# Rework of the kernel's tail: late expert rows split between the tensor and vector engines, the final norm reordered, value shares and weight copies rescheduled

A Trainium2 kernel in raw Bass, reviewed for correctness before it was run.

## The reference

~~~python
import jax, jax.numpy as jnp
from jax import lax
import numpy as np
D_MODEL = 2048
BATCH = 1
SEQ = 256
DEPTH = 1
MIX_WIDTH = D_MODEL
POOL_WIDTH = MIX_WIDTH // 2
POOL_WINDOWS = (2, 4, 8, 16)
POOL_GROUP = POOL_WIDTH // len(POOL_WINDOWS)
FOX_WIDTH = MIX_WIDTH - POOL_WIDTH
FOX_HEADS = 8
FOX_HEAD_DIM = FOX_WIDTH // FOX_HEADS
Q_BLOCK = 128
IN_COLS = POOL_WIDTH + 3 * FOX_WIDTH + FOX_HEADS
N_MEM = 256
XATTN_HEADS = 4
XATTN_HEAD_DIM = D_MODEL // XATTN_HEADS
PEER_HEADS = 8
PEER_KEYS = 128
PEER_EXPERTS = PEER_KEYS * PEER_KEYS
PEER_QUERY_DIM = 256
PEER_HALF = PEER_QUERY_DIM // 2
PEER_TOPK = 16
PEER_TOKEN_CHUNK = 128
EPS = 1e-6
kernel_name = "hymba_pool_fox_peer_layer"
def rms_norm(x, g):
    xf = x.astype(jnp.float32)
    y = xf * lax.rsqrt(jnp.mean(xf * xf, axis=-1, keepdims=True) + EPS)
    return (y * g.astype(jnp.float32)).astype(x.dtype)
def causal_window_mean(x, w):
    S = x.shape[1]
    cs = jnp.pad(jnp.cumsum(x.astype(jnp.float32), axis=1), ((0, 0), (1, 0), (0, 0)))
    upper = cs[:, 1:]
    lower = jnp.pad(cs, ((0, 0), (w - 1, 0), (0, 0)))[:, :S]
    count = jnp.minimum(jnp.arange(S) + 1, w).astype(jnp.float32)[None, :, None]
    return ((upper - lower) / count).astype(x.dtype)
def pool_mixer(a, pool_w, pool_scale):
    B, S, _ = a.shape
    groups = a.reshape(B, S, len(POOL_WINDOWS), POOL_GROUP)
    diffs = jnp.stack([causal_window_mean(groups[:, :, i], w) - groups[:, :, i]
                       for i, w in enumerate(POOL_WINDOWS)], axis=2)
    y = jnp.einsum('bsgc,gcd->bsgd', diffs, pool_w).reshape(B, S, POOL_WIDTH)
    return y * pool_scale
def forgetting_attention(q, k, v, f_logit):
    B, S, H, Dh = q.shape
    c = jnp.cumsum(jax.nn.log_sigmoid(f_logit.astype(jnp.float32)), axis=1).transpose(0, 2, 1)
    qh = q.transpose(0, 2, 1, 3) * (Dh ** -0.5)
    kh = k.transpose(0, 2, 1, 3)
    vh = v.transpose(0, 2, 1, 3)
    outs = []
    for start in range(0, S, Q_BLOCK):
        end = start + Q_BLOCK
        s = jnp.einsum('bhqd,bhkd->bhqk', qh[:, :, start:end], kh[:, :, :end]).astype(jnp.float32)
        s = s + c[:, :, start:end, None] - c[:, :, None, :end]
        causal = jnp.arange(end)[None, :] <= jnp.arange(start, end)[:, None]
        s = jnp.where(causal, s, -jnp.inf)
        p = jax.nn.softmax(s, axis=-1).astype(vh.dtype)
        outs.append(jnp.einsum('bhqk,bhkd->bhqd', p, vh[:, :, :end]))
    o = jnp.concatenate(outs, axis=2)
    return o.transpose(0, 2, 1, 3).reshape(B, S, H * Dh)
def memory_cross_attention(h, m, wq, wk, wv, wo):
    B, S, D = h.shape
    M = m.shape[1]
    q = (h @ wq).reshape(B, S, XATTN_HEADS, XATTN_HEAD_DIM)
    k = (m @ wk).reshape(B, M, XATTN_HEADS, XATTN_HEAD_DIM)
    v = (m @ wv).reshape(B, M, XATTN_HEADS, XATTN_HEAD_DIM)
    s = jnp.einsum('bshd,bmhd->bhsm', q, k).astype(jnp.float32) * (XATTN_HEAD_DIM ** -0.5)
    p = jax.nn.softmax(s, axis=-1).astype(v.dtype)
    o = jnp.einsum('bhsm,bmhd->bshd', p, v).reshape(B, S, D)
    return o @ wo
def peer_ffn(h, w_query, sub_keys, expert_u, expert_v):
    B, S, D = h.shape
    q = (h @ w_query).reshape(B, S, PEER_HEADS, 2, PEER_HALF)
    scores = jnp.einsum('bshcd,hckd->bshck', q, sub_keys).astype(jnp.float32)
    s_top, i_top = lax.top_k(scores, PEER_TOPK)
    cand = s_top[..., 0, :, None] + s_top[..., 1, None, :]
    cand_idx = i_top[..., 0, :, None] * PEER_KEYS + i_top[..., 1, None, :]
    cand = cand.reshape(B, S, PEER_HEADS, PEER_TOPK * PEER_TOPK)
    cand_idx = cand_idx.reshape(B, S, PEER_HEADS, PEER_TOPK * PEER_TOPK)
    best, pos = lax.top_k(cand, PEER_TOPK)
    expert_idx = jnp.take_along_axis(cand_idx, pos, axis=-1)
    gate = jax.nn.softmax(best, axis=-1).astype(h.dtype)
    T = B * S
    n_chunks = T // PEER_TOKEN_CHUNK
    K = PEER_HEADS * PEER_TOPK
    xs = h.reshape(n_chunks, PEER_TOKEN_CHUNK, D)
    idx = expert_idx.reshape(n_chunks, PEER_TOKEN_CHUNK, K)
    gs = gate.reshape(n_chunks, PEER_TOKEN_CHUNK, K)
    def chunk_fn(args):
        xc, ic, gc = args
        u = jnp.take(expert_u, ic, axis=0)
        act = jax.nn.gelu(jnp.einsum('ckd,cd->ck', u, xc), approximate=False)
        vv = jnp.take(expert_v, ic, axis=0)
        return jnp.einsum('ck,ckd->cd', gc * act, vv)
    out = lax.map(chunk_fn, (xs, idx, gs))
    return out.reshape(B, S, D)
def setup_inputs(seed: int = 0) -> dict:
    key = jax.random.key(seed)
    ks = jax.random.split(key, 24)
    n = jax.random.normal
    D = D_MODEL
    f32 = jnp.float32
    return {
        "x": n(ks[0], (BATCH, SEQ, D), f32),
        "mem": n(ks[1], (BATCH, N_MEM, D), f32),
        "mix_norm": 1.0 + 0.05 * n(ks[2], (DEPTH, D), f32),
        "w_in": n(ks[3], (DEPTH, D, IN_COLS), f32) * D ** -0.5,
        "b_forget": 3.0 + 0.1 * n(ks[4], (DEPTH, FOX_HEADS), f32),
        "pool_w": n(ks[5], (DEPTH, len(POOL_WINDOWS), POOL_GROUP, POOL_GROUP), f32) * POOL_GROUP ** -0.5,
        "pool_scale": 1.0 + 0.1 * n(ks[6], (DEPTH, POOL_WIDTH), f32),
        "w_out": n(ks[7], (DEPTH, MIX_WIDTH, D), f32) * MIX_WIDTH ** -0.5,
        "xattn_norm": 1.0 + 0.05 * n(ks[8], (DEPTH, D), f32),
        "mem_norm": 1.0 + 0.05 * n(ks[9], (DEPTH, D), f32),
        "xattn_wq": n(ks[10], (DEPTH, D, D), f32) * D ** -0.5,
        "xattn_wk": n(ks[11], (DEPTH, D, D), f32) * D ** -0.5,
        "xattn_wv": n(ks[12], (DEPTH, D, D), f32) * D ** -0.5,
        "xattn_wo": n(ks[13], (DEPTH, D, D), f32) * D ** -0.5,
        "peer_norm": 1.0 + 0.05 * n(ks[14], (DEPTH, D), f32),
        "peer_wq": n(ks[15], (DEPTH, D, PEER_HEADS * PEER_QUERY_DIM), f32) * D ** -0.5,
        "peer_sub_keys": n(ks[16], (DEPTH, PEER_HEADS, 2, PEER_KEYS, PEER_HALF), f32) * PEER_HALF ** -0.5,
        "peer_u": n(ks[17], (DEPTH, PEER_EXPERTS, D), f32) * D ** -0.5,
        "peer_v": n(ks[18], (DEPTH, PEER_EXPERTS, D), f32) * 0.3,
        "final_norm": 1.0 + 0.05 * n(ks[19], (D,), f32),
    }
def reference(x, mem, mix_norm, w_in, b_forget, pool_w, pool_scale, w_out,
              xattn_norm, mem_norm, xattn_wq, xattn_wk, xattn_wv, xattn_wo,
              peer_norm, peer_wq, peer_sub_keys, peer_u, peer_v, final_norm):
    B, S, _ = x.shape
    h = x
    for l in range(DEPTH):
        a = rms_norm(h, mix_norm[l])
        proj = a @ w_in[l]
        o0 = POOL_WIDTH
        a_pool = proj[..., :o0]
        q = proj[..., o0:o0 + FOX_WIDTH].reshape(B, S, FOX_HEADS, FOX_HEAD_DIM)
        k = proj[..., o0 + FOX_WIDTH:o0 + 2 * FOX_WIDTH].reshape(B, S, FOX_HEADS, FOX_HEAD_DIM)
        v = proj[..., o0 + 2 * FOX_WIDTH:o0 + 3 * FOX_WIDTH].reshape(B, S, FOX_HEADS, FOX_HEAD_DIM)
        f_logit = proj[..., o0 + 3 * FOX_WIDTH:] + b_forget[l]
        y_pool = pool_mixer(a_pool, pool_w[l], pool_scale[l])
        y_fox = forgetting_attention(q, k, v, f_logit)
        h = h + jnp.concatenate([y_pool, y_fox], axis=-1) @ w_out[l]
        m = rms_norm(mem, mem_norm[l])
        h = h + memory_cross_attention(rms_norm(h, xattn_norm[l]), m,
                                       xattn_wq[l], xattn_wk[l], xattn_wv[l], xattn_wo[l])
        h = h + peer_ffn(rms_norm(h, peer_norm[l]), peer_wq[l], peer_sub_keys[l], peer_u[l], peer_v[l])
    return rms_norm(h, final_norm)
_drawn_inputs = setup_inputs
def setup_inputs(seed=0):
    import zlib
    import numpy as np
    out = dict(_drawn_inputs(seed))
    spreads = {}
    factors = {'b_forget': 24.424, 'xattn_norm': 5.683, 'mem_norm': 4.429, 'peer_norm': 6.705}
    for name, (base, spread) in spreads.items():
        noise = np.random.default_rng([zlib.crc32(name.encode()), seed]).standard_normal(out[name].shape)
        drawn = base * np.exp(spread * noise) if base else spread * noise
        out[name] = __import__('jax').numpy.asarray(drawn.astype(out[name].dtype))
    for name, factor in factors.items():
        out[name] = (out[name] * factor).astype(out[name].dtype)
    return out
~~~

## The kernel before

This version passed the check below.

Parts that the change does not touch are left out, as marked.

~~~python
import concourse.bass as bass
from concourse import mybir
from contextlib import ExitStack
class Steps:
    def __init__(self, engine, semaphore, passed=None):
        self.engine, self.semaphore, self.passed, self.n = engine, semaphore, passed, 0
    def __call__(self, instruction, apart=False):
        instruction.then_inc(self.semaphore, 1)
        self.n, self.steps = self.n + 1, self.steps + 1
        self.engine.wait_ge(self.semaphore, self.n)
        if apart:
            self.engine.sem_inc(self.passed, 1)
    steps = 0
    def enter(self, i, per_turn):
        self.start, self.steps, self.per_turn = self.n, 0, per_turn
        self.n = i * per_turn + self.start
    def leave(self, turns):
        assert self.steps == self.per_turn, (self.steps, self.per_turn)
        self.n = self.start + turns * self.per_turn
def hybrid_layer(
    nc: bass.Bass, x, mem, mix_norm, w_in, b_forget, pool_w, pool_scale, w_out, xattn_norm, mem_norm,
    xattn_wq, xattn_wk, xattn_wv, xattn_wo, peer_norm, peer_wq, peer_sub_keys, peer_u, peer_v,
    final_norm, out,
):
    F32, F32R, BF16, U32 = mybir.dt.float32, mybir.dt.float32r, mybir.dt.bfloat16, mybir.dt.uint32
    ALU, ACT, AX = mybir.AluOpType, mybir.ActivationFunctionType, mybir.AxisListType
    P = 128
    S, D = x.shape[1], x.shape[2]
    TT = S // P
    KT = D // P
    PW = pool_scale.shape[1]
    FH = b_forget.shape[1]
    FD = (D - PW) // FH
    WINDOWS = (2, 4, 8, 16)
    GT = PW // len(WINDOWS) // P
    XH = 4
    XT = D // XH // P
    XSCALE, FSCALE = float(D // XH) ** -0.5, float(FD) ** -0.5
    PH = peer_sub_keys.shape[1]
    KEYS = peer_sub_keys.shape[3]
    TOP = 16
    EPS = 1e-6
    LOW, MASKED = -3.0e38, -1.0e30
    assert TT == 2 and FD == P and XT == 4 and KEYS == P and S == mem.shape[1]
    CW, KC = 512, 2
    CH = KT // KC
    RING = 4
    HALF = CH // 2
    CT = CW // P
    assert HALF == RING
    ITEMS = {}
# ... lines 52 to 55 left out
    LAST = at - 1
    T_IN = (PW + 2 * (D - PW)) // CW
    GROUPS = TT * PH
# ... lines 59 to 61 left out
    KB = 1024
# ... lines 63 to 77 left out
    SLOTS = 3 * RING
# ... lines 79 to 115 left out
    DENSE = 48
    WHOLE = 2
    FROM = KEYS - DENSE
    WB = 8
    BATCHES = P // WB
    HS = TOP * PH
# ... lines 122 to 124 left out
    VS = 4
# ... lines 126 to 138 left out
    NG = 4 * KT + PW // P
    gain_rows = put("gain_rows", [NG, P], F32)
    gains = put("gains", [P, NG], F32)
    G_MIX, G_MEM, G_X, G_PEER, G_POOL = 0, KT, 2 * KT, 3 * KT, 4 * KT
# ... lines 143 to 186 left out
    with ExitStack() as ctx:
        acc = ctx.enter_context(nc.psum_tensor("acc", [P, 2, 2, CW], F32))
        misc = ctx.enter_context(nc.psum_tensor("misc", [P, 4, CW], F32))
        def sem(name):
            return ctx.enter_context(nc.semaphore(name))
# ... lines 192 to 228 left out
        HW = CW // 2
        WKC = KC * CW // HW
        FIRST = ITEMS["peer"][0]
# ... lines 232 to 236 left out
        PAIRS = KT // 2
# ... lines 238 to 242 left out
        PC = CH * ITEMS["peer"][1]
        TILE0 = PH * TOP
        def v_slot(i):
            return v_parts[i // 2][:, i % 2, :]
        def u_index(n):
# ... lines 248 to 251 left out
        def u_before(n):
            return max((i for i in range(n) if u_index(i) == u_index(n)), default=None)
        def last_dot(slot):
            return max(n for n in range(GROUPS * TOP) if u_index(n) == slot)
        def scatters(p, k):
            if p < PH or k < 2:
                return range(0)
            if p < GROUPS - WHOLE:
                b = 3 * (p - PH) + (k - 8) // 3
                return range(b, b + 1) if k in (8, 11, 14) and b < BATCHES else range(0)
            b = BATCHES + 8 * (p - GROUPS + WHOLE)
            return range(b + (k - 2) * 8 // 14, b + (k - 1) * 8 // 14)
        def u_turn(n):
            return sum(u_index(i) == u_index(n) for i in range(n + 1))
        LATE = TILE0 - TOP
        def by_pe(m):
            return m >= LATE and m % 2 == 1
        def late_turn(m):
            return TILE0 + (m - LATE) // 2
        def added_before(m):
            return sum(not by_pe(i) for i in range(m))
        FIRST_V = 4
        def v_share(p):
            if p < 2:
                return range(0, FIRST_V * p)
            if p < PH:
                return range(FIRST_V + 6 * (p - 2), FIRST_V + 6 * (p - 1))
            at = FIRST_V + 6 * (PH - 2) + 11 * (p - PH)
            return range(at, min(at + 11, TILE0))
        def taken(p, k):
            n = len(v_share(p))
            return n if k >= TOP else sum(TOP * i + n < k * n for i in range(n))
        def late_slot(m):
            return (m + 4) % V2S
        def score_batch(b):
            return (b * HW, HW) if b < 2 else ((b - 1) * CW, CW)
        @block.sync
        def _(sp):
            def item(n, w, i, first=False, chunks=range(CH)):
                for j in chunks:
                    if not (first and j < RING):
                        sp.wait_ge((lo_even, lo_odd)[j % 2], n * HALF + (j // 2 - 1))
                    sp.dma_start(raw[:, j % RING, :, :],
                                 w[:, j * KC:(j + 1) * KC, bass.ts(i, CW)]).then_inc(raw_landed[j % RING], 16)
            for t in range(TT):
                sp.dma_start(h[:, t, :], x[0, t * P:(t + 1) * P, :]).then_inc(x_landed[t], 16)
            n0, _ = ITEMS["in"]
            item(n0, w_in_r, 0, first=True, chunks=range(1))
            for v, r in ((mix_norm, G_MIX), (mem_norm, G_MEM), (xattn_norm, G_X), (peer_norm, G_PEER), (pool_scale, G_POOL)):
                v2 = v.rearrange("o (k p) -> (o k) p", p=P)
# ... lines 302 to 342 left out
            for t in range(DENSE):
# ... lines 344 to 348 left out
                if t == 8:
                    sp.wait_ge(dot_done, GROUPS * TOP)
                    sp.dma_start(final_gain[:, :], final_norm.rearrange("(o d) -> o d", o=1).to_broadcast([P, D])).then_inc(fgain_landed, 16)
            for c in range(TT):
                for half in range(2):
                    sp.wait_ge((y_scaled, y_ready)[half], c + 1)
                    cols = slice(half * D // 2, (half + 1) * D // 2)
                    sp.dma_start(out[0, c * P:(c + 1) * P, cols], y_out[:, 1 - c, cols]).then_inc(out_landed, 16)
            sp.wait_ge(out_landed, 16 * 2 * TT)
        @block.gpsimd
        def _(pool):
# ... lines 360 to 402 left out
            def gather_v(n, slot, landed):
                last = FROM * KEYS - 1 if n // TOP < GROUPS - WHOLE else KEYS * KEYS - 1
                nc.gpsimd.indirect_dma_start(
                    out=v_slot(slot), out_offset=None, in_=v_rows,
                    in_offset=bass.IndirectOffsetOnAxis(ap=idx[:, n // TOP, n % TOP:n % TOP + 1], axis=0),
                    bounds_check=last, oob_is_err=False).then_inc(landed, 16)
            pool.wait_ge(routed, 1)
            pool.wait_ge(chunk_used, ITEMS["peer"][0] * CH)
            for k in range(TOP):
                gather_u(0, k)
            def first_values(n):
                if n >= VS:
                    pool.wait_ge(v_used, n - VS + 1)
                elif n == 2:
                    pool.wait_ge(peer_used, PC - CH)
# ... lines 418 to 430 left out
            for m in range(TILE0):
                slot = late_slot(m)
                if m >= V2S and by_pe(m - V2S):
                    pool.wait_ge(v_used, late_turn(m - V2S) + 1)
                elif m >= V2S:
                    pool.wait_ge(v_added, added_before(m - V2S + 1))
                elif slot < VS:
                    pool.wait_ge(v_used, TILE0 - VS + slot + 1)
                else:
                    pool.wait_ge(dot_done, GROUPS * TOP)
                gather_v(TILE0 + m, slot, late_landed[slot])
        @block.scalar
        def _(act):
            def high_parts(n, half, first=False, chunks=None):
                for j in chunks or range(half * HALF, half * HALF + HALF):
                    act.wait_ge(raw_landed[j % RING], n * (2 * 16) + 16 * (j // RING + 1))
                    if not first:
                        act.wait_ge(chunk_used, n * CH + (j - RING + 1))
                    nc.scalar.activation(w_hi[:, j % RING, :, :], raw[:, j % RING, :, :], ACT.Copy).then_inc(hi_done, 1)
            def square_sums(src, i, before, fresh=False):
                for t in range(TT):
                    if not fresh:
                        act.wait_ge(squares, before * TT + (t - 1))
                    nc.scalar.activation(junk[:, t, :], src(t), ACT.Square, accum_out=sq[:, t, bass.ds(i, 1)]).then_inc(squares, 1)
            def root(k):
                act.wait_ge(var_ready, k)
# ... lines 457 to 467 left out
            act.wait_ge(x_landed[1], 16)
            nc.scalar.activation(normed[:, 1, D // 2:], h[:, 1, D // 2:], ACT.Square, accum_out=sq[:, 1, 1:2]).then_inc(x_squared, 1)
            act.wait_ge(table_ready, 1)
            root(1)
# ... lines 472 to 539 left out
            for f in range(FH):
                if f == FH // 2:
                    high_parts(n0 + 1, 1)
                for t in range(TT):
                    part = foxs[:, f, t * P:(2 * t + 1) * P]
                    nc.scalar.activation(part, part, ACT.Exp, bias=fneg[:, f, t:t + 1], scale=FSCALE,
                                         accum_out=fsum[:, f, t:t + 1]).then_inc(fexp_done, 1)
            high_parts(n0 + 2, 0)
            high_parts(n0 + 2, 1)
# ... lines 549 to 575 left out
            def x_exps(i):
                q = i % 2
                for t in range(TT):
                    act.wait_ge(xneg_ready, i * TT + t + 1)
                    nc.scalar.activation(xp[:, i, t, :], misc[:, 2 * q + t, 0:S], ACT.Exp, bias=xneg[:, q, t:t + 1],
                                         scale=xfac[:, t:t + 1], accum_out=xsum[:, q, t:t + 1]).then_inc(xexp_done, 1)
            residual_items("out", t2_hi, G_X, PAIR0["h1"], 4)
            n0, items = ITEMS["q"]
# ... lines 584 to 600 left out
            def gate_exp(g):
                act.wait_ge(nbest_ready, g + 1)
                nc.scalar.activation(exps[:, :], best[:, :], ACT.Exp, bias=neg_best[:, 0:1],
                                     accum_out=exp_sum[:, 0:1]).then_inc(gexp_done, 1)
            def diagonals(ns):
                for n in ns:
                    act.wait_ge(wts_ready, n // TOP + 1)
                    if n >= 4:
                        act.wait_ge(v_used, n - 3)
                    nc.scalar.activation(diag[:, n % 4, :], ident[:, :], ACT.Copy,
                                         scale=low_wts[:, n // TOP, n % TOP:n % TOP + 1]).then_inc(diag_ready, 1)
            def late_diagonal(m):
                n = late_turn(m)
                act.wait_ge(v_used, n - 3)
                nc.scalar.activation(diag[:, n % 4, :], ident[:, :], ACT.Copy,
                                     scale=low_wts[:, PH + m // TOP, m % TOP:m % TOP + 1]).then_inc(diag_ready, 1)
            def weights_T(b):
                c, t = b // BATCHES, b % BATCHES * WB
                act.wait_ge(wT_done, b + 1)
                nc.scalar.activation(wT[c][:, :, t:t + WB], acc[:, 0, b % 2, 0:WB * DENSE].rearrange("p (t x) -> p x t", x=DENSE),
                                     ACT.Copy).then_inc(wT_copied, 1)
            def key_one_hots(b):
                t, q, rows = b % BATCHES * WB, b % 2, HS if b < BATCHES else HS - WHOLE * TOP
                act.wait_ge(lists_copied, b // BATCHES + 1)
                if b >= 2:
                    act.wait_ge(wT_done, b - 1)
# ... lines 627 to 631 left out
                nc.scalar.activation(hotA[0:rows, q, :, :], hotA[0:rows, q, :, :], ACT.Relu, scale=-2.0, bias=1.0).then_inc(key_hot, 1)
            def gelu(g, q, c):
                act.wait_ge(dots_summed, g + 1)
                nc.scalar.activation(acts[:, q, :], dot_sums[:, q, :], ACT.Gelu, scale=rstd[:, c:c + 1]).then_inc(gelu_done, 1)
            def period(p):
                share = v_share(p)
                for k in range(TOP):
                    diagonals(share[taken(p, k):taken(p, k + 1)])
                    if k == 2 and p in (PH, GROUPS - WHOLE):
                        key_one_hots(0 if p == PH else BATCHES)
                    if k == 5 and p + 1 < GROUPS:
                        gate_exp(p + 1)
                    for b in scatters(p, k):
                        if (b + 1) % BATCHES:
                            key_one_hots(b + 1)
                        weights_T(b)
                gelu(p, p % 2, p // PH)
            def finish(c):
                for i in range(4):
                    act.wait_ge(y_added, 4 * c + i + 1)
                    if c or i >= 2:
                        act.wait_ge(y_squared, 4 * c + i - 1)
                    nc.scalar.activation(junk[:, i % 2, :], y_sum[:, c, i * CW:(i + 1) * CW], ACT.Square,
                                         accum_out=sq[:, c, i:i + 1]).then_inc(y_squared, 1)
                act.wait_ge(y_var, c + 1)
                nc.scalar.activation(rt[:, c:c + 1], ss[:, c:c + 1], ACT.Sqrt).then_inc(y_root, 1)
                act.wait_ge(y_rstd, c + 1)
                nc.scalar.activation(y_out[:, 1 - c, 0:D // 2], y_out[:, 1 - c, 0:D // 2], ACT.Copy, scale=rstd[:, c:c + 1]).then_inc(y_scaled, 1)
            def evacuate_queries(i):
                act.wait_ge(peer_used, i * CH + CH)
                if i >= 2:
                    act.wait_ge(ps_done, TT * i)
                if i == 0:
                    nc.scalar.activation(pq[:, 0, CT // 2:, :], acc[:, 1, 0, :].rearrange("p (c s) -> p c s", s=S), ACT.Copy).then_inc(acc_free, 1)
                    return
                nc.scalar.activation(pq[:, i % 2, :, :], acc[:, (i + 1) % 2, :, :].rearrange("p b (c s) -> p (b c) s", s=S),
                                     ACT.Copy).then_inc(acc_free, 1)
            def peer_scores(b):
                at, width = score_batch(b)
# ... lines 671 to 675 left out
            act.wait_ge(peer_used, HALF)
            nc.scalar.activation(pq[:, 0, 0:2, P:S], acc[:, 0, 1, 0:2 * P].rearrange("p (c s) -> p c s", s=P), ACT.Copy).then_inc(head_read, 1)
            act.wait_ge(rstd_ready, 4)
            act.wait_ge(ps_done, 2)
            at, width = score_batch(0)
            nc.scalar.activation(scores[:, 1, at:at + width], misc[:, 1, 0:width], ACT.Copy, scale=rstd[:, 1:2]).then_inc(second_scores, 1)
            gate_exp(0)
            evacuate_queries(0)
            peer_scores(1)
            evacuate_queries(1)
            peer_scores(2)
            gate_exp(1)
            evacuate_queries(2)
            peer_scores(3)
            gelu(0, 0, 0)
            gate_exp(2)
            evacuate_queries(items - 1)
            peer_scores(items)
            diagonals(v_share(1))
            gelu(1, 1, 0)
            for p in range(2, GROUPS):
                period(p)
            nc.scalar.activation(warm[:, :], zeros[:, 0:1], ACT.Sqrt).then_inc(table_ready, 1)
            act.wait_ge(wts_ready, GROUPS)
            for m in range(LATE + 1, TILE0, 2):
                if m == LATE + 5:
                    finish(0)
                late_diagonal(m)
            finish(1)
        @block.vector
        def _(dve):
            step = Steps(dve, dve_step, passed=passed)
            def low_parts(n, half, chunks=None):
                for j in chunks or range(half * HALF + 1, half * HALF + HALF, 2):
                    dve.wait_ge(hi_done, n * CH + (j + 1))
                    nc.vector.tensor_tensor(w_lo[:, j % RING, :, :], raw[:, j % RING, :, :],
                                            w_hi[:, j % RING, :, :].bitcast(F32), ALU.subtract).then_inc(lo_odd, 1)
            def reciprocal_root(k, sums):
                if sums is not None:
                    dve.wait_ge(squares, sums)
                    step(nc.vector.tensor_reduce(ss[:, :], sq[:, :, :], AX.X, ALU.add))
                nc.vector.tensor_scalar(ss[:, :], ss[:, :], 1.0 / D, EPS, ALU.mult, ALU.add).then_inc(var_ready, 1)
                dve.wait_ge(root_ready, k)
                nc.vector.reciprocal(rstd[:, :], rt[:, :]).then_inc(rstd_ready, 1)
# ... lines 720 to 728 left out
            def evacuate(n, q, dst):
                dve.wait_ge(chunk_used, n * CH + CH)
                nc.vector.tensor_copy(dst, acc[:, q, :, :]).then_inc(acc_free, 1)
            def transposed(q):
                return acc[:, q, :, :].rearrange("p b (c s) -> p (b c) s", s=S)
# ... lines 734 to 747 left out
            for half in range(2):
                cols = slice(half * D // 2, (half + 1) * D // 2)
                nc.vector.tensor_scalar(normed[:, 0, cols], h[:, 0, cols], rstd[:, 0:1], None, ALU.mult).then_inc(normed_ready[0], 1)
            dve.wait_ge(gains_T, 1)
            nc.vector.tensor_copy(gains[:, :], misc[:, 3, 0:NG]).then_inc(gains_ready, 1)
# ... lines 753 to 779 left out
            step(nc.vector.tensor_scalar(fz[:, :], misc[0:FH, 0, 0:S], bf[:, 0:1], None, ALU.add))
            nc.vector.scalar_tensor_tensor(fa[:, :], fz[:, :], -1.0, fz[:, :], ALU.mult, ALU.max).then_inc(fa_ready, 1)
            dve.wait_ge(fa_ready, 1)
            step(nc.vector.tensor_scalar(fz[:, :], fz[:, :], 0.0, None, ALU.min))
# ... lines 784 to 821 left out
            def score_max(u):
                f, t = u // TT, u % TT
                dve.wait_ge(qk_done, u + 1)
                nc.vector.tensor_tensor_reduce(
                    out=foxs[:, f, t * P:(2 * t + 1) * P], in0=misc[:, u % 2, 0:(t + 1) * P], in1=mask[:, (1 - t) * P:2 * P],
                    scale=1.0, scalar=LOW, op0=ALU.add, op1=ALU.max, accum_out=fmax[:, f, t:t + 1]).then_inc(qk_read, 1)
            def mem_lo(p):
                pair_lo(tr_hi, PAIRS + p + 1, mem_bank(p), t2_hi, t2_lo, 2 * p, G_MEM)
# ... lines 830 to 838 left out
            low_parts(T_IN + 1, 0, chunks=(3,))
            nc.vector.tensor_scalar(normed[:, 0, :], normed[:, 0, :], rstd[:, 0:1], None, ALU.mult).then_inc(normed_ready[0], 1)
            for j in range(CH):
                score_max(CH + j)
# ... lines 843 to 848 left out
            dve.wait_ge(qk_read, FH * TT)
            nc.vector.tensor_scalar(fneg[:, :, :], fmax[:, :, :], -FSCALE, None, ALU.mult).then_inc(fneg_ready, 1)
            mem_lo(3)
            evacuate(T_IN + 1, 1, foxv[:, :, CW:2 * CW])
# ... lines 853 to 906 left out
            def residual_items(name, hi, lo, gain, pair0):
                n0, items = ITEMS[name]
                for i in range(items):
# ... lines 910 to 919 left out
                    nc.vector.tensor_tensor(hs[:, i % 2, :, :], acc[:, i % 2, :, :], h[:, :, i * CW:(i + 1) * CW],
                                            ALU.add).then_inc(acc_free, 1)
                    if n0 + i + 1 < FIRST:
                        low_parts(n0 + i + 1, 0, chunks=(3,))
# ... lines 924 to 928 left out
            def x_max(i):
                q = i % 2
                for t in range(TT):
                    dve.wait_ge(xs_done, i * TT + t + 1)
                    step(nc.vector.tensor_reduce(xmax[:, q, t:t + 1], misc[:, 2 * q + t, 0:S], AX.X, ALU.max))
                    nc.vector.tensor_scalar(xneg[:, q, t:t + 1], xmax[:, q, t:t + 1], xfac[:, t:t + 1], -1.0,
                                            ALU.mult, ALU.mult).then_inc(xneg_ready, 1)
            def x_norm(i):
                q = i % 2
                for t in range(TT):
                    dve.wait_ge(xexp_done, i * TT + t + 1)
                    step(nc.vector.reciprocal(xrec[:, q, t:t + 1], xsum[:, q, t:t + 1]))
                    nc.vector.tensor_scalar(xp[:, i, t, :], xp[:, i, t, :], xrec[:, q, t:t + 1], None,
                                            ALU.mult).then_inc(xp_ready, 1)
            residual_items("out", t2_hi, t2_lo, G_X, PAIR0["h1"])
            n0, items = ITEMS["q"]
# ... lines 945 to 976 left out
            dve.wait_ge(head_done, 1)
            nc.vector.tensor_copy(pq[:, 0, 0:2, 0:P], acc[:, 0, 0, 0:2 * P].rearrange("p (c s) -> p c s", s=P)).then_inc(head_read, 1)
            at, width = score_batch(0)
            dve.wait_ge(ps_done, 1)
            nc.vector.tensor_scalar(scores[:, 0, at:at + width], misc[:, 0, 0:width], rstd[:, 0:1], None, ALU.mult).then_inc(first_scores, 1)
            dve.wait_ge(first_scores, 1)
            def top16(rows):
# ... lines 984 to 1002 left out
            def route_experts(g):
                c = g // PH
                nc.vector.tensor_scalar(neg_best[:, :], best[:, 0:1], -1.0, None, ALU.mult).then_inc(nbest_ready, 1)
                nc.vector.tensor_scalar(ab[:, 0, :], pos[:, :], 4, None, ALU.logical_shift_right)
                step(nc.vector.tensor_scalar(ab[:, 1, :], pos[:, :], TOP - 1, None, ALU.bitwise_and))
# ... lines 1008 to 1014 left out
                nc.vector.scalar_tensor_tensor(idx[:, g, :], lists[:, 0, c, at], float(KEYS), lists[:, 1, c, at],
                                               ALU.mult, ALU.add).then_inc(routed, 1)
            def gates(g):
                dve.wait_ge(gexp_done, g + 1)
                step(nc.vector.reciprocal(exp_rec[:, :], exp_sum[:, :]))
                step(nc.vector.tensor_scalar(gate[:, g % 4, :], exps[:, :], exp_rec[:, 0:1], None, ALU.mult))
            def sum_dots(g, q):
                dve.wait_ge(dot_done, g * TOP + TOP)
                nc.vector.tensor_tensor(dot_sums[:, q, :], dots[:, q, 0, :], dots[:, q, 1, :], ALU.add).then_inc(dots_summed, 1)
            def weights(g):
                c, at = g // PH, slice(g % PH * TOP, (g % PH + 1) * TOP)
                dve.wait_ge(gelu_done, g + 1)
                step(nc.vector.tensor_tensor(lists[:, 2, c, at], acts[:, g % 2, :], gate[:, g % 4, :], ALU.mult))
                nc.vector.scalar_tensor_tensor(low_wts[:, g, :], lists[:, 0, c, at], float(FROM if g < GROUPS - WHOLE else KEYS), lists[:, 2, c, at],
                                               ALU.is_lt, ALU.mult).then_inc(wts_ready, 1)
            def take_lists(c):
                dve.wait_ge(lists_done, c + 1)
                rows = HS if c == 0 else HS - WHOLE * TOP
                if c:
                    dve.wait_ge(key_hot, BATCHES)
                    dve.wait_ge(hot_ready, BATCHES)
                nc.vector.tensor_copy(listsT[0:rows, :, :].rearrange("p a t -> p (a t)"), acc[0:rows, 1, 0, 0:3 * P]).then_inc(lists_copied, 1)
            def one_hots(b):
                t, q, rows = b % BATCHES * WB, b % 2, HS if b < BATCHES else HS - WHOLE * TOP
                if b >= 2:
                    dve.wait_ge(wT_done, b - 1)
                dve.wait_ge(lists_copied, b // BATCHES + 1)
                step(nc.vector.tensor_tensor(hotB[0:rows, q, :, :], listsT[0:rows, 0, t:t + WB].unsqueeze(2).to_broadcast([rows, WB, DENSE]),
                                             keys[0:rows, FROM:].unsqueeze(1).to_broadcast([rows, WB, DENSE]), ALU.is_equal))
                nc.vector.tensor_tensor(hotB[0:rows, q, :, :], hotB[0:rows, q, :, :],
                                        listsT[0:rows, 2, t:t + WB].unsqueeze(2).to_broadcast([rows, WB, DENSE]),
                                        ALU.mult).then_inc(hot_ready, 1)
            def dot_products(g, q, c, ks, first=False):
                for k in ks:
                    n = g * TOP + k
# ... lines 1050 to 1054 left out
                    nc.vector.tensor_tensor_reduce(out=product[:, D // 2:], in0=u_slot(n)[:, D // 2:], in1=hn[:, c, D // 2:], scale=1.0, scalar=0.0,
                                                   op0=ALU.mult, op1=ALU.add, accum_out=dots[:, q, 1, k:k + 1]).then_inc(dot_done, 1)
            def period(g):
                q, c, more = g % 2, g // PH, g + 1 < GROUPS
# ... lines 1059 to 1066 left out
                for k in range(2, TOP):
                    for b in scatters(g, k):
                        one_hots(b)
                    dot_products(g, q, c, range(k, k + 1))
                    if k == 3 and more:
                        route_pairs(g + 1)
                    if k == 5 and more:
                        route_experts(g + 1)
                    if k == 9 and more:
                        gates(g + 1)
                sum_dots(g, q)
            def add_values(m):
                dve.wait_ge(late_landed[late_slot(m)], 16 * (m // V2S + 1))
                if m:
                    dve.wait_ge(v_added, added_before(m))
                nc.vector.scalar_tensor_tensor(y_sum[:, 1, :], v_slot(late_slot(m)), low_wts[:, PH + m // TOP, m % TOP:m % TOP + 1],
                                               (y_sum if m else h)[:, 1, :], ALU.mult, ALU.add).then_inc(v_added, 1)
            def finish(c):
                dve.wait_ge(y_done, c + 1)
                for i in range(4):
                    cols = slice(i * CW, (i + 1) * CW)
                    if c == 0:
                        ins = nc.vector.tensor_tensor(y_sum[:, c, cols], misc[:, i, :], h[:, c, cols], ALU.add)
                    else:
                        ins = nc.vector.tensor_tensor(y_sum[:, c, cols], acc[:, i // 2, i % 2, :], y_sum[:, c, cols], ALU.add)
                    ins.then_inc(y_added, 1)
                dve.wait_ge(fgain_landed, 16)
                dve.wait_ge(y_added, 4 * c + 4)
                step(nc.vector.tensor_tensor(y_out[:, 1 - c, 0:D // 2], y_sum[:, c, 0:D // 2], final_gain[:, 0:D // 2], ALU.mult))
                dve.wait_ge(y_squared, 4 * (c + 1))
                step(nc.vector.tensor_reduce(ss[:, c:c + 1], sq[:, c, :], AX.X, ALU.add))
                nc.vector.tensor_scalar(ss[:, c:c + 1], ss[:, c:c + 1], 1.0 / D, EPS, ALU.mult, ALU.add).then_inc(y_var, 1)
                dve.wait_ge(y_root, c + 1)
                nc.vector.reciprocal(rstd[:, c:c + 1], rt[:, c:c + 1]).then_inc(y_rstd, 1)
                dve.wait_ge(y_rstd, c + 1)
                nc.vector.scalar_tensor_tensor(y_out[:, 1 - c, D // 2:D], y_sum[:, c, D // 2:D], rstd[:, c:c + 1], final_gain[:, D // 2:D],
                                               ALU.mult, ALU.mult).then_inc(y_ready, 1)
            def route(g):
                route_keys(g)
                route_pairs(g)
                route_experts(g)
            route(0)
            dot_products(0, 0, 0, range(0, 4), first=True)
            gates(0)
# ... lines 1111 to 1120 left out
            route_keys(2)
            dot_products(1, 1, 0, range(9, 11))
            route_pairs(2)
            dot_products(1, 1, 0, range(11, 13))
            route_experts(2)
            dot_products(1, 1, 0, range(13, 15))
            gates(2)
            dot_products(1, 1, 0, range(15, TOP))
            sum_dots(1, 1)
            for g in range(2, GROUPS):
                period(g)
            for m in range(TILE0):
                if m == 3:
                    weights(GROUPS - 1)
                if m == LATE:
                    finish(0)
                if not by_pe(m):
                    add_values(m)
            dve.wait_ge(v_added, added_before(TILE0))
            finish(1)
        @block.tensor
        def _(pe):
            def chunk_ready(n, j):
                pe.wait_ge((lo_even, lo_odd)[j % 2], n * HALF + (j // 2 + 1))
            def products(n, q, hi, lo, turned, between={}, ready=None):
                pe.wait_ge(acc_free, n + 1)
                for j in range(CH):
                    if ready is not None:
                        pe.wait_ge(ready[0], ready[1] + j + 1)
                    chunk_ready(n, j)
                    s = j % RING
                    for kk in range(KC):
                        kt = j * KC + kk
                        first, last = kt == 0, kt == KT - 1
                        if turned:
# ... lines 1156 to 1179 left out
            pe.wait_ge(small_landed, 16 * 5)
            nc.tensor.transpose(misc[:, 3, 0:NG], gain_rows[:, :], ident[0:NG, 0:NG]).then_inc(gains_T, 1)
            pe.wait_ge(normed_ready[0], 1)
            pe.wait_ge(normed_ready[1], 1)
            pe.wait_ge(gains_ready, 1)
            def normed_pair(p, wait0=None):
# ... lines 1186 to 1188 left out
                transposes(p, p % 4, lambda t, kk: normed[:, t, (2 * p + kk) * P:(2 * p + kk + 1) * P],
                           None if wait0 is None else tr_lo, (wait0 or 0) + p)
            for p in range(4):
                normed_pair(p)
# ... lines 1193 to 1206 left out
            def fox_scores(u):
# ... lines 1208 to 1216 left out
                nc.tensor.matmul(o, sel_r[:, f, :], cum_hi[:, 0:keys], start=False, stop=False)
                nc.tensor.matmul(o, sel_r[:, f, :], cum_lo[:, 0:keys], start=False, stop=True).then_inc(qk_done, 1)
            def pool_products(g):
                pe.wait_ge(diff_ready, len(WINDOWS))
# ... lines 1221 to 1253 left out
            def fox_values(j):
# ... lines 1255 to 1262 left out
                if j:
# ... lines 1264 to 1268 left out
                    nc.tensor.matmul(misc[:, 2 + e % 2, P:S], foxv[:, 1, e * P:(e + 1) * P], pT[:, e % 2, 2 * P:3 * P],
                                     start=False, stop=True).then_inc(fo_done, 1)
            assert items == 4 and FH == CH
            products(n0 + 2, 0, t2_hi, t2_lo, True)
# ... lines 1273 to 1344 left out
            def p_scores(b, ts=range(TT)):
# ... lines 1346 to 1355 left out
                for t in ts:
# ... lines 1357 to 1362 left out
                    ins.then_inc(ps_done, 1)
            def head_chunks(bank, half, j, cols):
                u, width = half * HALF + j, cols.stop - cols.start
                for kk in range(WKC):
# ... lines 1367 to 1413 left out
            query_item(3, HALF - 1)
            p_scores(4)
            pe.wait_ge(scores_ready, items)
            low = [misc[:, n, :] for n in range(4)]
            high = [acc[:, n // 2, n % 2, :] for n in range(4)]
            def take_values(n):
                pe.wait_ge(v_landed[n % VS], 16 * (n // VS + 1))
                pe.wait_ge(diag_ready, n + 1)
                for i, o in enumerate(low):
                    ins = nc.tensor.matmul(o, diag[:, n % 4, :], v_slot(n % VS)[:, i * CW:(i + 1) * CW], start=False, stop=False)
                ins.then_inc(v_used, 1)
            def take_late(m):
                n = late_turn(m)
                pe.wait_ge(late_landed[late_slot(m)], 16 * (m // V2S + 1))
                pe.wait_ge(diag_ready, n + 1)
                for i, o in enumerate(high):
                    ins = nc.tensor.matmul(o, diag[:, n % 4, :], v_slot(late_slot(m))[:, i * CW:(i + 1) * CW], start=False, stop=m == TILE0 - 1)
                return ins
            def turn_lists(c):
                pe.wait_ge(wts_ready, PH if c == 0 else GROUPS - WHOLE)
                if c:
                    pe.wait_ge(wT_copied, BATCHES)
                rows = HS if c == 0 else HS - WHOLE * TOP
                for a in range(3):
                    ins = nc.tensor.transpose(acc[0:rows, 1, 0, a * P:(a + 1) * P], lists[:, a, c, 0:rows], ident[:, :])
                ins.then_inc(lists_done, 1)
            def scatter_weights(b):
                rows = HS if b < BATCHES else HS - WHOLE * TOP
                pe.wait_ge(hot_ready, b + 1)
                pe.wait_ge(key_hot, b + 1)
                if b >= 2:
                    pe.wait_ge(wT_copied, b - 1)
# ... lines 1446 to 1457 left out
            for p in range(2, GROUPS):
# ... lines 1459 to 1462 left out
                    turn_lists(1)
                for k in range(TOP):
                    for n in share[taken(p, k):taken(p, k + 1)]:
                        take_values(n)
                    for b in scatters(p, k):
                        scatter_weights(b)
            pe.wait_ge(wT_copied, 2 * BATCHES)
            for t in range(DENSE):
                pe.wait_ge(tile_landed[t % 3], 16 * (t // 3 + 1))
                ins = dense_tile(t, 0)
                if t < DENSE - 3:
                    dense_tile(t, 1).then_inc(tile_used, 1)
            ins.then_inc(y_done, 1)
            for t in range(DENSE - 3, DENSE):
                dense_tile(t, 1)
            for m in range(LATE + 1, TILE0 - 1, 2):
                take_late(m).then_inc(v_used, 1)
            take_late(TILE0 - 1).then_inc(y_done, 1)
_INS = ['x', 'mem', 'mix_norm', 'w_in', 'b_forget', 'pool_w', 'pool_scale', 'w_out', 'xattn_norm', 'mem_norm', 'xattn_wq',
        'xattn_wk', 'xattn_wv', 'xattn_wo', 'peer_norm', 'peer_wq', 'peer_sub_keys', 'peer_u', 'peer_v', 'final_norm']
_OUTS = [((1, 256, 2048), 'float32')]
def kernel(**inputs):
    import numpy as _np
    import concourse.bacc as _bacc
    from concourse import mybir as _mybir
    from concourse.bass_utils import run_bass_kernel_spmd as _run
    nc = _bacc.Bacc("TRN2", target_bir_lowering=False, num_devices=1)
    arrays, args = {}, []
    for name in _INS:
        a = _np.ascontiguousarray(inputs[name])
        arrays[f"in_{name}_dram"] = a
        args.append(nc.dram_tensor(f"in_{name}_dram", a.shape, _mybir.dt.from_np(a.dtype), kind="ExternalInput").ap())
    for i, (shape, dtype) in enumerate(_OUTS):
        dt = _mybir.dt.from_np(_np.dtype(dtype))
        args.append(nc.dram_tensor(f"out_{i}_dram", shape, dt, kind="ExternalOutput").ap())
# ... lines 1498 to 1501 left out
~~~

## The change

The change shortens the end of the layer, where token tile 1 collects its last expert rows and is normalised. For the last three rows, the tensor engine takes columns 0:512 and the vector engine takes the rest. An identity matmul folds the vector engine's partial sum into PSUM bank 0, so that bank holds the finished first quarter. The final norm is cut into smaller steps that interleave with the remaining adds. Value rows are shared out 12 per period and then 8, and each `weights_T` copy moves one batch later so that ScalarE waits less.

~~~diff
--- before.py
+++ after.py
@@ -263,27 +263,32 @@
             return range(b + (k - 2) * 8 // 14, b + (k - 1) * 8 // 14)
         def u_turn(n):
             return sum(u_index(i) == u_index(n) for i in range(n + 1))
         LATE = TILE0 - TOP
+        SHARED = TILE0 - 3
+        BY_PE = (SHARED - 1 - LATE) // 2
         def by_pe(m):
-            return m >= LATE and m % 2 == 1
+            return LATE < m < SHARED - 1 and m % 2 == 1
         def late_turn(m):
-            return TILE0 + (m - LATE) // 2
+            return TILE0 + (m - LATE) // 2 if m < SHARED else TILE0 + BY_PE + m - SHARED
         def added_before(m):
             return sum(not by_pe(i) for i in range(m))
         FIRST_V = 4
         def v_share(p):
             if p < 2:
                 return range(0, FIRST_V * p)
             if p < PH:
                 return range(FIRST_V + 6 * (p - 2), FIRST_V + 6 * (p - 1))
-            at = FIRST_V + 6 * (PH - 2) + 11 * (p - PH)
-            return range(at, min(at + 11, TILE0))
+            if p < GROUPS - WHOLE:
+                return range(FIRST_V + 36 + 12 * (p - PH), FIRST_V + 48 + 12 * (p - PH))
+            return range(TILE0 - 8 * (GROUPS - p), TILE0 - 8 * (GROUPS - p - 1))
         def taken(p, k):
             n = len(v_share(p))
             return n if k >= TOP else sum(TOP * i + n < k * n for i in range(n))
         def late_slot(m):
             return (m + 4) % V2S
+        def high_bank(i):
+            return acc[:, i // 2, i % 2, :]
         def score_batch(b):
             return (b * HW, HW) if b < 2 else ((b - 1) * CW, CW)
         @block.sync
         def _(sp):
@@ -643,17 +648,29 @@
                         gate_exp(p + 1)
                     for b in scatters(p, k):
                         if (b + 1) % BATCHES:
                             key_one_hots(b + 1)
-                        weights_T(b)
+                        if b % BATCHES:
+                            weights_T(b - 1)
+                if p in (GROUPS - WHOLE - 1, GROUPS - 1):
+                    weights_T(BATCHES - 1 if p < GROUPS - 1 else 2 * BATCHES - 1)
                 gelu(p, p % 2, p // PH)
-            def finish(c):
+            def squares_0():
                 for i in range(4):
-                    act.wait_ge(y_added, 4 * c + i + 1)
-                    if c or i >= 2:
-                        act.wait_ge(y_squared, 4 * c + i - 1)
-                    nc.scalar.activation(junk[:, i % 2, :], y_sum[:, c, i * CW:(i + 1) * CW], ACT.Square,
-                                         accum_out=sq[:, c, i:i + 1]).then_inc(y_squared, 1)
+                    act.wait_ge(y_added, i + 1)
+                    if i >= 2:
+                        act.wait_ge(y_squared, i - 1)
+                    nc.scalar.activation(junk[:, i % 2, :], y_sum[:, 0, i * CW:(i + 1) * CW], ACT.Square,
+                                         accum_out=sq[:, 0, i:i + 1]).then_inc(y_squared, 1)
+            def squares_1():
+                act.wait_ge(y_done, 2)
+                for i in range(4):
+                    act.wait_ge(y_squared, 4 + i - 1)
+                    if i:
+                        act.wait_ge(y_added, 4 + i)
+                    nc.scalar.activation(junk[:, i % 2, :], y_sum[:, 1, i * CW:(i + 1) * CW] if i else high_bank(0), ACT.Square,
+                                         accum_out=sq[:, 1, i:i + 1]).then_inc(y_squared, 1)
+            def scaled(c):
                 act.wait_ge(y_var, c + 1)
                 nc.scalar.activation(rt[:, c:c + 1], ss[:, c:c + 1], ACT.Sqrt).then_inc(y_root, 1)
                 act.wait_ge(y_rstd, c + 1)
                 nc.scalar.activation(y_out[:, 1 - c, 0:D // 2], y_out[:, 1 - c, 0:D // 2], ACT.Copy, scale=rstd[:, c:c + 1]).then_inc(y_scaled, 1)
@@ -696,13 +713,18 @@
             for p in range(2, GROUPS):
                 period(p)
             nc.scalar.activation(warm[:, :], zeros[:, 0:1], ACT.Sqrt).then_inc(table_ready, 1)
             act.wait_ge(wts_ready, GROUPS)
-            for m in range(LATE + 1, TILE0, 2):
-                if m == LATE + 5:
-                    finish(0)
+            for m in range(LATE + 1, LATE + 6, 2):
                 late_diagonal(m)
-            finish(1)
+            squares_0()
+            scaled(0)
+            for m in range(LATE + 7, SHARED - 1, 2):
+                late_diagonal(m)
+            for m in range(SHARED, TILE0):
+                late_diagonal(m)
+            squares_1()
+            scaled(1)
         @block.vector
         def _(dve):
             step = Steps(dve, dve_step, passed=passed)
             def low_parts(n, half, chunks=None):
@@ -1078,22 +1100,38 @@
             def add_values(m):
                 dve.wait_ge(late_landed[late_slot(m)], 16 * (m // V2S + 1))
                 if m:
                     dve.wait_ge(v_added, added_before(m))
-                nc.vector.scalar_tensor_tensor(y_sum[:, 1, :], v_slot(late_slot(m)), low_wts[:, PH + m // TOP, m % TOP:m % TOP + 1],
-                                               (y_sum if m else h)[:, 1, :], ALU.mult, ALU.add).then_inc(v_added, 1)
-            def finish(c):
-                dve.wait_ge(y_done, c + 1)
+                at = 0 if m < SHARED else CW
+                nc.vector.scalar_tensor_tensor(y_sum[:, 1, at:], v_slot(late_slot(m))[:, at:], low_wts[:, PH + m // TOP, m % TOP:m % TOP + 1],
+                                               (y_sum if m else h)[:, 1, at:], ALU.mult, ALU.add).then_inc(v_added, 1)
+            def take_sums():
+                dve.wait_ge(v_used, TILE0 + BY_PE)
+                dve.wait_ge(v_added, added_before(SHARED))
+                step(nc.vector.tensor_tensor(y_sum[:, 1, CW:], acc[:, :, :, :].rearrange("p a b c -> p (a b c)")[:, CW:], y_sum[:, 1, CW:], ALU.add))
+            def add_last():
+                m = TILE0 - 1
+                dve.wait_ge(late_landed[late_slot(m)], 16 * (m // V2S + 1))
+                dve.wait_ge(v_added, added_before(m))
+                for i in range(1, 4):
+                    cols = slice(i * CW, (i + 1) * CW)
+                    nc.vector.scalar_tensor_tensor(y_sum[:, 1, cols], v_slot(late_slot(m))[:, cols], low_wts[:, PH + m // TOP, m % TOP:m % TOP + 1],
+                                                   y_sum[:, 1, cols], ALU.mult, ALU.add).then_inc(y_added, 1)
+            def first_sums():
+                dve.wait_ge(y_done, 1)
                 for i in range(4):
                     cols = slice(i * CW, (i + 1) * CW)
-                    if c == 0:
-                        ins = nc.vector.tensor_tensor(y_sum[:, c, cols], misc[:, i, :], h[:, c, cols], ALU.add)
-                    else:
-                        ins = nc.vector.tensor_tensor(y_sum[:, c, cols], acc[:, i // 2, i % 2, :], y_sum[:, c, cols], ALU.add)
-                    ins.then_inc(y_added, 1)
+                    nc.vector.tensor_tensor(y_sum[:, 0, cols], misc[:, i, :], h[:, 0, cols], ALU.add).then_inc(y_added, 1)
+            def gained(c):
                 dve.wait_ge(fgain_landed, 16)
-                dve.wait_ge(y_added, 4 * c + 4)
-                step(nc.vector.tensor_tensor(y_out[:, 1 - c, 0:D // 2], y_sum[:, c, 0:D // 2], final_gain[:, 0:D // 2], ALU.mult))
+                dve.wait_ge(y_added, 4 if c == 0 else 5)
+                if c:
+                    dve.wait_ge(y_done, 2)
+                    nc.vector.tensor_tensor(y_out[:, 0, 0:CW], high_bank(0), final_gain[:, 0:CW], ALU.mult)
+                    step(nc.vector.tensor_tensor(y_out[:, 0, CW:D // 2], y_sum[:, 1, CW:D // 2], final_gain[:, CW:D // 2], ALU.mult))
+                else:
+                    step(nc.vector.tensor_tensor(y_out[:, 1, 0:D // 2], y_sum[:, 0, 0:D // 2], final_gain[:, 0:D // 2], ALU.mult))
+            def scaled(c):
                 dve.wait_ge(y_squared, 4 * (c + 1))
                 step(nc.vector.tensor_reduce(ss[:, c:c + 1], sq[:, c, :], AX.X, ALU.add))
                 nc.vector.tensor_scalar(ss[:, c:c + 1], ss[:, c:c + 1], 1.0 / D, EPS, ALU.mult, ALU.add).then_inc(y_var, 1)
                 dve.wait_ge(y_root, c + 1)
@@ -1132,13 +1170,22 @@
             for m in range(TILE0):
                 if m == 3:
                     weights(GROUPS - 1)
                 if m == LATE:
-                    finish(0)
-                if not by_pe(m):
+                    first_sums()
+                if m == LATE + 3:
+                    gained(0)
+                if m == LATE + 5:
+                    scaled(0)
+                if m == SHARED:
+                    take_sums()
+                if m == TILE0 - 1:
+                    add_last()
+                elif not by_pe(m):
                     add_values(m)
-            dve.wait_ge(v_added, added_before(TILE0))
-            finish(1)
+            gained(1)
+            dve.wait_ge(y_added, 7)
+            scaled(1)
         @block.tensor
         def _(pe):
             def chunk_ready(n, j):
                 pe.wait_ge((lo_even, lo_odd)[j % 2], n * HALF + (j // 2 + 1))
@@ -1425,10 +1472,11 @@
             def take_late(m):
                 n = late_turn(m)
                 pe.wait_ge(late_landed[late_slot(m)], 16 * (m // V2S + 1))
                 pe.wait_ge(diag_ready, n + 1)
-                for i, o in enumerate(high):
-                    ins = nc.tensor.matmul(o, diag[:, n % 4, :], v_slot(late_slot(m))[:, i * CW:(i + 1) * CW], start=False, stop=m == TILE0 - 1)
+                for i, o in enumerate(high if m < SHARED else high[:1]):
+                    ins = nc.tensor.matmul(o, diag[:, n % 4, :], v_slot(late_slot(m))[:, i * CW:(i + 1) * CW], start=False,
+                                           stop=m in (SHARED - 2, TILE0 - 1) and (i > 0 or m >= SHARED))
                 return ins
             def turn_lists(c):
                 pe.wait_ge(wts_ready, PH if c == 0 else GROUPS - WHOLE)
                 if c:
@@ -1474,9 +1522,13 @@
                     dense_tile(t, 1).then_inc(tile_used, 1)
             ins.then_inc(y_done, 1)
             for t in range(DENSE - 3, DENSE):
                 dense_tile(t, 1)
-            for m in range(LATE + 1, TILE0 - 1, 2):
+            for m in range(LATE + 1, SHARED - 1, 2):
+                take_late(m).then_inc(v_used, 1)
+            pe.wait_ge(v_added, added_before(SHARED))
+            nc.tensor.matmul(high[0], ident[:, :], y_sum[:, 1, 0:CW], start=False, stop=False)
+            for m in range(SHARED, TILE0 - 1):
                 take_late(m).then_inc(v_used, 1)
             take_late(TILE0 - 1).then_inc(y_done, 1)
 _INS = ['x', 'mem', 'mix_norm', 'w_in', 'b_forget', 'pool_w', 'pool_scale', 'w_out', 'xattn_norm', 'mem_norm', 'xattn_wq',
         'xattn_wk', 'xattn_wv', 'xattn_wo', 'peer_norm', 'peer_wq', 'peer_sub_keys', 'peer_u', 'peer_v', 'final_norm']
~~~

## The check

The check is the build for the chip, then a run in the instruction-level simulator with its race detector on. The run must end, and the outputs must be finite and agree with the reference within bounds. The ways it can end:

A. it passes
B. a data race: two accesses to the same memory (SBUF, PSUM or DRAM) that nothing orders, a PSUM bank conflict among them
C. a semaphore race: a wait that different increments can meet, or an increment or clear that is not ordered with a wait and can change what the wait sees
D. deadlock or hang: instructions wait on each other for ever, whether the build finds the cycle, the simulator stops, or the run times out
E. NaN or inf turns up in an output or on the way
F. wrong values: finite, but they differ from the reference by more than the check allows
G. a read of memory that was never written or still holds another tile's data, or an access out of bounds
H. the build refuses the kernel: no space, an operand or instruction that the hardware rules do not allow, or a check of the builder such as low-precision accumulation
I. the chip stops the program with an error

## The review, before the run

**Numbers.** TILE0=128, LATE=112, SHARED=125 and BY_PE=6. `by_pe` selects 113, 115, 117, 119, 121 and 123. `late_turn` maps these to 128..133, and 125..127 to 134..136, with no gap.

**v_share.** Periods 8..13 cover 40..111, period 14 covers 112..119 and period 15 covers 120..127. All 128 rows appear once. `taken` reaches 11 of 12 (7 of 8) at k=15 and the full count at k=16. The highest group needed is 7, whose weights are ready before period 14. The pool loop that consumes the shares is not shown. In the same order as PE it likely stays acyclic, since from row 4 on the wait in `first_values` is only for take n-4.

**Delayed weights_T.** `scatter_weights(b)` needs `key_hot` b+1 and `wT_copied` b-1. ScalarE issues both `key_one_hots(b)` and `weights_T(b-2)` in iteration b-1, so there is no cycle. Batches 15 and 31 are copied at the ends of periods 13 and 15. `turn_lists(1)` waits for 16 copies and the dense phase for 32; both are reached. Banks alternate by b%2 and remain guarded.

**diag ring.** `late_diagonal` waits for `v_used >= n-3`. The first three need at most 127, already met by the early takes. 119 needs 128, and 127 needs 133. `squares_0` and `scaled(0)` need VectorE only up to m=117, whose rows do not depend on the later diagonals. No deadlock was found.

**v_used and v_added.** Take 123 brings `v_used` to 134, exactly the `TILE0 + BY_PE` that `take_sums` waits for. VectorE increments `v_added` 119 times through m=124, matching `added_before(SHARED)`, and 121 times before `add_last`. Late slots are reused only for m-V2S, well before row 125 for any plausible ring size.

**Identity matmul.** It reads `y_sum[:, 1, 0:CW]` after 119 adds. Later writers touch only `CW:`. `ident` serves fp32 transposes, and `y_sum` appears to be fp32. Bank 0 stays open until m=127; banks 1..3 stop at m=123.

**Sums.** Bank 0 holds dense, PE rows, h plus VectorE rows, and 125..127. Columns 512 and up get acc banks 1..3 once, then 125..127. Nothing is missing or counted twice.

**take_sums against PE.** VectorE reads banks 1..3 while PE writes only bank 0. VectorE has a single PSUM input.

**Final norm.** `y_added` reaches 4 and then 7; the waits are 5 for columns 512:1024 and 7 before the last half. `y_squared` waits of 3, 4, 5 and 6 protect the two `junk` slots. The first product in `gained(1)` has no increment, but the following `step` on the same engine covers it, as already done for `ab` in `route_experts`.

**Least trusted place.** ScalarE runs Square on `high_bank(0)` after `act.wait_ge(y_done, 2)`. VectorE runs `y_out[:, 0, 0:CW] = high_bank(0) * final_gain` after `dve.wait_ge(y_done, 2)`. Both read `acc[:, 0, 0, :]` on all partitions, and nothing orders one read against the other.

The Trainium skill's PSUM page says that two engines on one bank and quadrant at once collide, two reads included. `dve.wait_ge(y_squared, 5)` before the product would close it.

The bytes are only read, so this is no ordinary data race. In time, VectorE must first work through three 512-column adds. PE and ScalarE need only one 512-column matmul and one Square, so the Square probably ends first. The outcome depends on whether the detector counts unordered reads of one bank as a conflict.

Everything else that is visible closes by count.

A 0.56, B 0.33, C 0.01, D 0.03, E 0.01, F 0.02, G 0.01, H 0.02, I 0.01

Forecast: A.

## The result

The version failed with a data race.

~~~text
PsumBankConflict: PSUM bank conflict (core 0): Activation READ(acc) and the earlier DVE READ(acc) both use PSUM bank 0, partitions 0-31, and nothing orders them: the earlier instruction is DVE instruction #2056 and engine Activation is only synchronized with DVE instructions through #2049. Two engines may not access one 2048-byte PSUM bank within the same 32-partition quadrant at the same time, reads included and whether or not their bytes overlap (here partitions 0-127 on DVE and 0-127 on Activation): the bank is one single-ported RAM per partition and the hardware does not arbitrate. On trn2 the NEFF runs to completion and NRT reports TRAINIUM_NC_ERROR_TYPE_PSUM_COLLISION (NRT_EXEC_COMPLETED_WITH_ERR, code 1004), a colliding read can return corrupted data and a colliding Activation or DVE write is mostly dropped; measured for every pairing of a PE write, an Activation read or write and a DVE read or write in one block, clean across quadrants and across banks. Order the two with a semaphore wait, or put them on different banks. (neuron-cc's scheduler fences such pairs, in a pass concourse does not run; Tile serializes the accesses to each PSUM bank.)
Prior Instruction I-8079 : DVE TensorTensor wait:S[y_done]>=2 out=[dt.float32@y_out_108_set:[[4096, 128], [1, 512]]] in=[dt.float32@acc_set:[[2048, 128], [1, 512]], dt.float32@final_gain_102_set:[[2048, 128], [1, 512]]] op=AluOpType.mult 
Current Instruction I-4828 : ACT Activation wait:S[y_squared]>=3 out=[dt.bfloat16@junk_112_set:[[1024, 128], [1, 512]], dt.float32@sq_117_set+4:[[8, 128], [1, 1]]] in=[dt.float32@acc_set:[[2048, 128], [1, 512]], 0, 1, 0] func=ActivationFunctionType.Square  update:S[y_squared]++1
~~~

## The repair

A later version passed the same check. Against the failing version:

~~~diff
--- before.py
+++ after.py
@@ -1119,21 +1119,21 @@
             def first_sums():
                 dve.wait_ge(y_done, 1)
                 for i in range(4):
                     cols = slice(i * CW, (i + 1) * CW)
                     nc.vector.tensor_tensor(y_sum[:, 0, cols], misc[:, i, :], h[:, 0, cols], ALU.add).then_inc(y_added, 1)
             def gained(c):
                 dve.wait_ge(fgain_landed, 16)
                 dve.wait_ge(y_added, 4 if c == 0 else 5)
                 if c:
-                    dve.wait_ge(y_done, 2)
-                    nc.vector.tensor_tensor(y_out[:, 0, 0:CW], high_bank(0), final_gain[:, 0:CW], ALU.mult)
-                    step(nc.vector.tensor_tensor(y_out[:, 0, CW:D // 2], y_sum[:, 1, CW:D // 2], final_gain[:, CW:D // 2], ALU.mult))
+                    nc.vector.tensor_tensor(y_out[:, 0, CW:D // 2], y_sum[:, 1, CW:D // 2], final_gain[:, CW:D // 2], ALU.mult)
+                    dve.wait_ge(y_squared, 5)
+                    step(nc.vector.tensor_tensor(y_out[:, 0, 0:CW], high_bank(0), final_gain[:, 0:CW], ALU.mult))
                 else:
                     step(nc.vector.tensor_tensor(y_out[:, 1, 0:D // 2], y_sum[:, 0, 0:D // 2], final_gain[:, 0:D // 2], ALU.mult))
             def scaled(c):
                 dve.wait_ge(y_squared, 4 * (c + 1))
                 step(nc.vector.tensor_reduce(ss[:, c:c + 1], sq[:, c, :], AX.X, ALU.add))
                 nc.vector.tensor_scalar(ss[:, c:c + 1], ss[:, c:c + 1], 1.0 / D, EPS, ALU.mult, ALU.add).then_inc(y_var, 1)
                 dve.wait_ge(y_root, c + 1)
                 nc.vector.reciprocal(rstd[:, c:c + 1], rt[:, c:c + 1]).then_inc(y_rstd, 1)
                 dve.wait_ge(y_rstd, c + 1)
~~~

## Why

**The fault.** Two engines read PSUM bank 0 of `acc` once the tensor engine has finished, and no semaphore orders one read against the other.

- **ScalarE.** `squares_1` waits `act.wait_ge(y_done, 2)`. On trip i=0 it also waits for `y_squared` to reach 4+0-1 = 3. It skips `y_added`, because that wait stands under `if i:`. It then squares `high_bank(0)`.
- **VectorE.** `gained(1)` waits for `fgain_landed`, for `y_added` 5 and `dve.wait_ge(y_done, 2)`. It then runs `nc.vector.tensor_tensor(y_out[:, 0, 0:CW], high_bank(0), final_gain[:, 0:CW], ALU.mult)`.

`high_bank(0)` is `acc[:, 0, 0, :]`, 512 fp32 on 128 partitions, which is one whole 2 KiB bank. `y_done` orders each reader after the tensor engine's last matmul, not after the other reader. `y_squared` 3 is met by ScalarE's own earlier squares.

**The message matches.** The current instruction waits `S[y_squared]>=3` and reads 512 columns of `acc`, which is trip i=0. The prior one waits `S[y_done]>=2` and multiplies `acc` by `final_gain`.

The two numbers also fit. By this Square, ScalarE learns of VectorE's work after `scaled(0)` only through the tensor engine, which waits `pe.wait_ge(v_added, added_before(SHARED))`. That is 119 increments, the last from row 124.

Counting only VectorE's data instructions after row 124 gives:

- one in `take_sums`;
- one each for rows 125 and 126;
- three in `add_last`;
- the bank-0 product.

That makes seven, and 2056 - 2049 = 7. The message does not state that waits are left out of its numbering, so this is an agreement and not a proof.

Before the change, `finish(1)` read `acc` on VectorE alone, and ScalarE squared `y_sum` after `y_added`. The new Square straight from PSUM brought in the second reader.

**The repair.** The line that cures is `dve.wait_ge(y_squared, 5)` before the bank-0 product. `squares_0` gives four increments, and the fifth belongs to the Square of bank 0. VectorE therefore reads only after that Square has completed. This is a real order between the engines, not a way of quieting the checker.

The removed `dve.wait_ge(y_done, 2)` is no longer needed. ScalarE waits for `y_done` 2 before the fifth square, so `y_squared` 5 implies it.

No cycle arises. That Square needs the tensor engine and earlier squares, and nothing that VectorE issues after its new wait.

Moving the `CW:D // 2` product ahead of the wait does not touch the fault. That product reads `y_sum`, so it can run while the Square holds the bank. The wait alone, with the old order of products, should suffice (not run).

The rest of the change is unchanged in the version that passed: the new shares, the delayed `weights_T` copies, the identity matmul, `take_sums` and the counts.

**Not settled.** The message says that nothing orders the reads. It does not say whether they overlapped in simulated time.

## On a chip

Yes, if the two reads overlap in time: the Trainium skill's PSUM page reports that a ScalarE read and a VectorE read of one bank and quadrant raise `PSUM_COLLISION` (status 1004) and mostly return wrong data to the readers. Here that could spoil the sum of squares, and through it every output column of token tile 1, or the first 512 output columns alone. Nothing shown tells whether they would overlap on a chip, and no semaphore prevents it.

## The review in hindsight

The review named the cause and even the wait that cures it, `y_squared` 5, but forecast A.

It went wrong after the diagnosis, at "The outcome depends on whether the detector counts unordered reads of one bank as a conflict". The review had itself just cited the page by which two reads collide, and case B includes a PSUM bank conflict. Little was left open.

It also let an estimate of time stand in for an order: "so the Square probably ends first". The tool lists the VectorE read as the earlier one. The estimate was beside the point in any case, because the two waits in the code, `act.wait_ge(y_done, 2)` and `dve.wait_ge(y_done, 2)`, are met by the same event and put neither read after the other.

The review's own finding, "nothing orders one read against the other", together with the page it cited, was ground enough to forecast B. Nothing in the result contradicts the remaining counts in the review: the repaired version passes with those lines unchanged.

## What to carry to other kernels

When a change lets an engine read a PSUM bank directly where it used to read an SBUF copy, list every engine that touches that bank × quadrant and find a semaphore between each pair, reads included. Two consumers that wait on the same producer's semaphore are ordered by it after the producer, but not against each other. An estimate of which one finishes first is not an order. Work that does not need the bank can be placed before the added wait, as the repair does.
